# Moving the last window sum of the causal pooling into PSUM and reordering the pooling work of the even layer's in-projection

A Trainium2 kernel in raw Bass, reviewed for correctness before it was run.

## The reference

~~~python
import math
import jax
import jax.numpy as jnp
from jax import lax
import numpy as np
D_MODEL = 1024
BATCH = 1
SEQ = 512
DEPTH = 2
DEC_BATCH = 1
DEC_SEQ = 32
PAST_LEN = 128
CHUNK = 64
N_PAIRS = DEPTH // 2
EPS = 1e-6
NEG_INF = -1e30
ROPE_THETA = 500000.0
HEAD_DIM = 64
ROT_DIM = HEAD_DIM // 4
Q_BLOCK = 128
POOL_WINDOWS = (2, 4, 8, 16)
POOL_GROUP = D_MODEL // 8
D_A = len(POOL_WINDOWS) * POOL_GROUP
POOL_STATE = max(POOL_WINDOWS) - 1
H_B = D_MODEL // 128
HKV_B = 2
GQA_B = H_B // HKV_B
WINDOW = 128
WIN_CHUNKS = WINDOW // CHUNK
D_B = H_B * HEAD_DIM
D_EVEN_IN = D_A + D_B + 2 * HKV_B * HEAD_DIM
H_C = 4
DK_C = 64
DV_C = 128
GATE_RANK = 16
GATE_NORM = 16.0
D_CQK = H_C * DK_C
D_C = H_C * DV_C
H_D = 4
HD_D = 64
D_D = H_D * 2 * HD_D
D_ODD_IN = 2 * D_CQK + 2 * D_C + GATE_RANK + 3 * D_D
D_FF = 2816
CONV_W = 3
kernel_name = 'hybrid_streaming_encoder_step'
def rms_norm(x, w):
    xf = x.astype(jnp.float32)
    y = xf * lax.rsqrt(jnp.mean(xf * xf, axis=-1, keepdims=True) + EPS)
    return (y * w.astype(jnp.float32)).astype(x.dtype)
def rope_partial(x, pos):
    half = ROT_DIM // 2
    inv = jnp.exp(-math.log(ROPE_THETA) * jnp.arange(half, dtype=jnp.float32) * (2.0 / ROT_DIM))
    ang = pos.astype(jnp.float32)[:, None] * inv[None, :]
    shape = (1, pos.shape[0]) + (1,) * (x.ndim - 3) + (half,)
    cos = jnp.cos(ang).reshape(shape)
    sin = jnp.sin(ang).reshape(shape)
    xr = x[..., :ROT_DIM].astype(jnp.float32)
    x1, x2 = xr[..., :half], xr[..., half:]
    rot = jnp.concatenate([x1 * cos - x2 * sin, x2 * cos + x1 * sin], axis=-1)
    return jnp.concatenate([rot.astype(x.dtype), x[..., ROT_DIM:]], axis=-1)
def sink_softmax(s, sink):
    sink = sink.astype(jnp.float32)
    m = jnp.maximum(jnp.max(s, axis=-1, keepdims=True), sink)
    e = jnp.exp(s - m)
    return e / (jnp.sum(e, axis=-1, keepdims=True) + jnp.exp(sink - m))
def pool_mixer(u, prev, pos, w_pool, scale):
    b, l, _ = u.shape
    ext = jnp.concatenate([prev.astype(u.dtype), u], axis=1).astype(jnp.float32)
    csum = jnp.concatenate([jnp.zeros((b, 1, D_A), jnp.float32), jnp.cumsum(ext, axis=1)], axis=1)
    base = POOL_STATE + 1
    outs = []
    for g, w in enumerate(POOL_WINDOWS):
        lo, hi = g * POOL_GROUP, (g + 1) * POOL_GROUP
        total = csum[:, base:base + l, lo:hi] - csum[:, base - w:base - w + l, lo:hi]
        count = jnp.minimum(w, pos + 1).astype(jnp.float32)[None, :, None]
        diff = total / count - ext[:, POOL_STATE:, lo:hi]
        outs.append(jnp.einsum('blc,cd->bld', diff, w_pool[g].astype(jnp.float32)))
    y = jnp.concatenate(outs, axis=-1) * scale.astype(jnp.float32)
    return y.astype(u.dtype), ext[:, -POOL_STATE:].astype(u.dtype)
def swa_prompt(q, k, v, sinks):
    b, s = q.shape[:2]
    nc = s // CHUNK
    scale = HEAD_DIM ** -0.5
    qc = q.reshape(b, nc, CHUNK, HKV_B, GQA_B, HEAD_DIM)
    def banded(t):
        tc = t.reshape(b, nc, CHUNK, HKV_B, HEAD_DIM)
        tp = jnp.concatenate([jnp.zeros((b, WIN_CHUNKS) + tc.shape[2:], t.dtype), tc], axis=1)
        return jnp.concatenate([tp[:, j:j + nc] for j in range(WIN_CHUNKS + 1)], axis=2)
    kb, vb = banded(k), banded(v)
    src_chunk = jnp.arange(nc)[:, None] - WIN_CHUNKS + jnp.repeat(jnp.arange(WIN_CHUNKS + 1), CHUNK)[None, :]
    valid = src_chunk >= 0
    sc = jnp.einsum('bnqhgd,bnkhd->bnhgqk', qc, kb).astype(jnp.float32) * scale
    sc = jnp.where(valid[None, :, None, None, None, :], sc, NEG_INF)
    p = sink_softmax(sc, sinks.reshape(HKV_B, GQA_B)[None, None, :, :, None, None])
    o = jnp.einsum('bnhgqk,bnkhd->bnqhgd', p.astype(v.dtype), vb)
    return o.reshape(b, s, D_B)
def swa_sample(q, k, v, k_cache, v_cache, sinks):
    b, l = q.shape[:2]
    scale = HEAD_DIM ** -0.5
    k_all = jnp.concatenate([k_cache.astype(k.dtype), k], axis=1)
    v_all = jnp.concatenate([v_cache.astype(v.dtype), v], axis=1)
    qg = q.reshape(b, l, HKV_B, GQA_B, HEAD_DIM)
    sc = jnp.einsum('bqhgd,bkhd->bhgqk', qg, k_all).astype(jnp.float32) * scale
    p = sink_softmax(sc, sinks.reshape(HKV_B, GQA_B)[None, :, :, None, None])
    o = jnp.einsum('bhgqk,bkhd->bqhgd', p.astype(v.dtype), v_all).reshape(b, l, D_B)
    rows = k_cache.shape[1]
    return o, k_all[:, -rows:], v_all[:, -rows:]
def even_mixer(h, pos, prompt, pool_prev, swa_k_c, swa_v_c, w_in, w_pool, pool_scale, sinks, w_out):
    b, l, _ = h.shape
    z = h @ w_in
    u, q, k, v = jnp.split(z, [D_A, D_A + D_B, D_A + D_B + HKV_B * HEAD_DIM], axis=-1)
    ya, pool_new = pool_mixer(u, pool_prev, pos, w_pool, pool_scale)
    q = rope_partial(q.reshape(b, l, H_B, HEAD_DIM), pos)
    k = rope_partial(k.reshape(b, l, HKV_B, HEAD_DIM), pos)
    v = v.reshape(b, l, HKV_B, HEAD_DIM)
    if prompt:
        yb = swa_prompt(q, k, v, sinks)
        k_new, v_new = k[:, -WINDOW:], v[:, -WINDOW:]
    else:
        yb, k_new, v_new = swa_sample(q, k, v, swa_k_c, swa_v_c, sinks)
    y = jnp.concatenate([ya, yb], axis=-1) @ w_out
    return y, pool_new, k_new, v_new
def gla_chunked(q, k, v, log_a, s0):
    b, l, h, dk = q.shape
    dv = v.shape[-1]
    blk = min(CHUNK, l)
    n = l // blk
    def split(t):
        return t.reshape(b, n, blk, h, t.shape[-1]).transpose(1, 0, 3, 2, 4)
    causal = jnp.tril(jnp.ones((blk, blk), dtype=bool))
    def step(state, inp):
        qb, kb, vb, gb = inp
        cum = jnp.cumsum(gb, axis=2)
        q_dec = qb * jnp.exp(cum)
        k_dec = kb * jnp.exp(-cum)
        att = jnp.where(causal, jnp.einsum('bhqd,bhkd->bhqk', q_dec, k_dec), 0.0)
        out = jnp.einsum('bhqk,bhkv->bhqv', att, vb) + jnp.einsum('bhqd,bhdv->bhqv', q_dec, state)
        last = cum[:, :, -1:, :]
        new_state = (jnp.exp(last[:, :, 0, :])[..., None] * state
                     + jnp.einsum('bhkd,bhkv->bhdv', kb * jnp.exp(last - cum), vb))
        return new_state, out
    s_fin, o = lax.scan(step, s0, (split(q), split(k), split(v), split(log_a)))
    return o.transpose(1, 0, 3, 2, 4).reshape(b, l, h, dv), s_fin
def diff_prompt(q, k, v, lam):
    b, s = q.shape[:2]
    nb = s // Q_BLOCK
    scale = HD_D ** -0.5
    qb = q.reshape(b, nb, Q_BLOCK, H_D, 2, HD_D).transpose(1, 0, 2, 3, 4, 5)
    key_chunk = jnp.arange(s) // CHUNK
    def one_block(args):
        qi, i = args
        sc = jnp.einsum('bqhcd,bkhcd->bhcqk', qi, k).astype(jnp.float32) * scale
        q_chunk = (i * Q_BLOCK + jnp.arange(Q_BLOCK)) // CHUNK
        mask = key_chunk[None, :] <= q_chunk[:, None]
        p = jax.nn.softmax(jnp.where(mask, sc, NEG_INF), axis=-1)
        a = p[:, :, 0] - lam * p[:, :, 1]
        return jnp.einsum('bhqk,bkhv->bqhv', a.astype(v.dtype), v)
    o = lax.map(one_block, (qb, jnp.arange(nb)))
    return o.transpose(1, 0, 2, 3, 4).reshape(b, s, H_D, 2 * HD_D)
def diff_sample(q, k, v, k_cache, v_cache, lam):
    scale = HD_D ** -0.5
    k_all = jnp.concatenate([k_cache.astype(k.dtype), k], axis=1)
    v_all = jnp.concatenate([v_cache.astype(v.dtype), v], axis=1)
    sc = jnp.einsum('bqhcd,bkhcd->bhcqk', q, k_all).astype(jnp.float32) * scale
    p = jax.nn.softmax(sc, axis=-1)
    a = p[:, :, 0] - lam * p[:, :, 1]
    return jnp.einsum('bhqk,bkhv->bqhv', a.astype(v.dtype), v_all)
def odd_mixer(h, pos, prompt, s_prev, diff_k_c, diff_v_c, w_in, w_gate2, b_gate, gla_norm_w,
              lam_params, diff_norm_w, w_out, lambda_init):
    b, l, _ = h.shape
    f32 = jnp.float32
    z = h @ w_in
    i1 = D_CQK
    i2 = i1 + D_CQK
    i3 = i2 + D_C
    i4 = i3 + D_C
    i5 = i4 + GATE_RANK
    i6 = i5 + D_D
    i7 = i6 + D_D
    cq, ck, cv, cg, cr, dq, dk, dvv = jnp.split(z, [i1, i2, i3, i4, i5, i6, i7], axis=-1)
    log_a = jax.nn.log_sigmoid((cr @ w_gate2 + b_gate).astype(f32)) / GATE_NORM
    qg = cq.reshape(b, l, H_C, DK_C).astype(f32) * (DK_C ** -0.5)
    kg = ck.reshape(b, l, H_C, DK_C).astype(f32)
    vg = cv.reshape(b, l, H_C, DV_C).astype(f32)
    og, s_new = gla_chunked(qg, kg, vg, log_a.reshape(b, l, H_C, DK_C), s_prev.astype(f32))
    og = rms_norm(og, gla_norm_w)
    yc = (og.reshape(b, l, D_C) * jax.nn.silu(cg.astype(f32))).astype(h.dtype)
    q = rope_partial(dq.reshape(b, l, H_D, 2, HD_D), pos)
    k = rope_partial(dk.reshape(b, l, H_D, 2, HD_D), pos)
    v = dvv.reshape(b, l, H_D, 2 * HD_D)
    lp = lam_params.astype(f32)
    lam = jnp.exp(jnp.sum(lp[0] * lp[1])) - jnp.exp(jnp.sum(lp[2] * lp[3])) + lambda_init
    if prompt:
        od = diff_prompt(q, k, v, lam)
    else:
        od = diff_sample(q, k, v, diff_k_c, diff_v_c, lam)
    od = rms_norm(od, diff_norm_w) * (1.0 - lambda_init)
    yd = od.reshape(b, l, D_D).astype(h.dtype)
    y = jnp.concatenate([yc, yd], axis=-1) @ w_out
    return y, s_new.astype(h.dtype), k, v
def conv_ffn(h, conv_prev, w_up, conv_w, conv_b, w_down):
    b, l, _ = h.shape
    gate, val = jnp.split(h @ w_up, 2, axis=-1)
    ext = jnp.concatenate([conv_prev.astype(h.dtype), gate], axis=1)
    conv = conv_b
    for j in range(CONV_W):
        conv = conv + ext[:, j:j + l] * conv_w[j]
    y = (jax.nn.gelu(conv) * val) @ w_down
    return y, ext[:, -(CONV_W - 1):]
def trunk(x, pos, prompt, cache_pool, cache_swa_k, cache_swa_v, state_gla, cache_diff_k, cache_diff_v,
          cache_ffn_conv, norm_mix_w, norm_ffn_w, final_norm_w, even_w_in, pool_w, pool_scale, swa_sinks,
          even_w_out, odd_w_in, gla_w_gate2, gla_b_gate, gla_norm_w, diff_lambda, diff_norm_w, odd_w_out,
          ffn_w_up, ffn_conv_w, ffn_conv_b, ffn_w_down):
    b = x.shape[0]
    pools, swa_ks, swa_vs, glas, diff_ks, diff_vs, ffns = [], [], [], [], [], [], []
    for layer in range(DEPTH):
        p = layer // 2
        h = rms_norm(x, norm_mix_w[layer])
        if layer % 2 == 0:
            pool_prev = jnp.zeros((b, POOL_STATE, D_A), x.dtype) if prompt else cache_pool[p]
            y, pool_new, k_new, v_new = even_mixer(
                h, pos, prompt, pool_prev,
                None if prompt else cache_swa_k[p], None if prompt else cache_swa_v[p],
                even_w_in[p], pool_w[p], pool_scale[p], swa_sinks[p], even_w_out[p])
            pools.append(pool_new)
            swa_ks.append(k_new)
            swa_vs.append(v_new)
        else:
            s_prev = jnp.zeros((b, H_C, DK_C, DV_C), jnp.float32) if prompt else state_gla[p]
            lambda_init = 0.8 - 0.6 * math.exp(-0.3 * layer)
            y, s_new, k_new, v_new = odd_mixer(
                h, pos, prompt, s_prev,
                None if prompt else cache_diff_k[p], None if prompt else cache_diff_v[p],
                odd_w_in[p], gla_w_gate2[p], gla_b_gate[p], gla_norm_w[p], diff_lambda[p],
                diff_norm_w[p], odd_w_out[p], lambda_init)
            glas.append(s_new)
            diff_ks.append(k_new)
            diff_vs.append(v_new)
        x = x + y
        h = rms_norm(x, norm_ffn_w[layer])
        conv_prev = jnp.zeros((b, CONV_W - 1, D_FF), x.dtype) if prompt else cache_ffn_conv[layer]
        y, conv_new = conv_ffn(h, conv_prev, ffn_w_up[layer], ffn_conv_w[layer], ffn_conv_b[layer], ffn_w_down[layer])
        ffns.append(conv_new)
        x = x + y
    return (rms_norm(x, final_norm_w), jnp.stack(pools), jnp.stack(swa_ks), jnp.stack(swa_vs),
            jnp.stack(glas), jnp.stack(diff_ks), jnp.stack(diff_vs), jnp.stack(ffns))
def setup_inputs(seed: int = 0) -> dict:
    key = jax.random.key(seed)
    ks = iter(list(jax.random.split(key, 32)))
    def nrm(shape, scale):
        return scale * jax.random.normal(next(ks), shape, jnp.float32)
    def gain(shape):
        return 1.0 + 0.05 * jax.random.normal(next(ks), shape, jnp.float32)
    swa_rows = min(WINDOW, PAST_LEN)
    return {
        'x_prompt': nrm((BATCH, SEQ, D_MODEL), 1.0),
        'x_sample': nrm((DEC_BATCH, DEC_SEQ, D_MODEL), 1.0),
        'cache_pool': nrm((N_PAIRS, DEC_BATCH, POOL_STATE, D_A), 1.0),
        'cache_swa_k': nrm((N_PAIRS, DEC_BATCH, swa_rows, HKV_B, HEAD_DIM), 1.0),
        'cache_swa_v': nrm((N_PAIRS, DEC_BATCH, swa_rows, HKV_B, HEAD_DIM), 1.0),
        'state_gla': nrm((N_PAIRS, DEC_BATCH, H_C, DK_C, DV_C), 0.5),
        'cache_diff_k': nrm((N_PAIRS, DEC_BATCH, PAST_LEN, H_D, 2, HD_D), 1.0),
        'cache_diff_v': nrm((N_PAIRS, DEC_BATCH, PAST_LEN, H_D, 2 * HD_D), 1.0),
        'cache_ffn_conv': nrm((DEPTH, DEC_BATCH, CONV_W - 1, D_FF), 1.0),
        'norm_mix_w': gain((DEPTH, D_MODEL)),
        'norm_ffn_w': gain((DEPTH, D_MODEL)),
        'final_norm_w': gain((D_MODEL,)),
        'even_w_in': nrm((N_PAIRS, D_MODEL, D_EVEN_IN), D_MODEL ** -0.5),
        'pool_w': nrm((N_PAIRS, len(POOL_WINDOWS), POOL_GROUP, POOL_GROUP), POOL_GROUP ** -0.5),
        'pool_scale': gain((N_PAIRS, D_A)),
        'swa_sinks': nrm((N_PAIRS, H_B), 1.0),
        'even_w_out': nrm((N_PAIRS, D_A + D_B, D_MODEL), (D_A + D_B) ** -0.5),
        'odd_w_in': nrm((N_PAIRS, D_MODEL, D_ODD_IN), D_MODEL ** -0.5),
        'gla_w_gate2': nrm((N_PAIRS, GATE_RANK, D_CQK), GATE_RANK ** -0.5),
        'gla_b_gate': nrm((N_PAIRS, D_CQK), 0.1),
        'gla_norm_w': gain((N_PAIRS, DV_C)),
        'diff_lambda': nrm((N_PAIRS, 4, HD_D), 0.1),
        'diff_norm_w': gain((N_PAIRS, 2 * HD_D)),
        'odd_w_out': nrm((N_PAIRS, D_C + D_D, D_MODEL), (D_C + D_D) ** -0.5),
        'ffn_w_up': nrm((DEPTH, D_MODEL, 2 * D_FF), D_MODEL ** -0.5),
        'ffn_conv_w': nrm((DEPTH, CONV_W, D_FF), 0.5),
        'ffn_conv_b': nrm((DEPTH, D_FF), 0.02),
        'ffn_w_down': nrm((DEPTH, D_FF, D_MODEL), D_FF ** -0.5),
    }
def reference(x_prompt, x_sample, cache_pool, cache_swa_k, cache_swa_v, state_gla, cache_diff_k, cache_diff_v,
              cache_ffn_conv, norm_mix_w, norm_ffn_w, final_norm_w, even_w_in, pool_w, pool_scale, swa_sinks,
              even_w_out, odd_w_in, gla_w_gate2, gla_b_gate, gla_norm_w, diff_lambda, diff_norm_w, odd_w_out,
              ffn_w_up, ffn_conv_w, ffn_conv_b, ffn_w_down):
    weights = (norm_mix_w, norm_ffn_w, final_norm_w, even_w_in, pool_w, pool_scale, swa_sinks, even_w_out,
               odd_w_in, gla_w_gate2, gla_b_gate, gla_norm_w, diff_lambda, diff_norm_w, odd_w_out,
               ffn_w_up, ffn_conv_w, ffn_conv_b, ffn_w_down)
    pos_p = jnp.arange(x_prompt.shape[1])
    pos_s = PAST_LEN + jnp.arange(x_sample.shape[1])
    (y_prompt, new_pool_p, new_swa_k_p, new_swa_v_p, new_gla_p, new_diff_k_p, new_diff_v_p,
     new_ffn_p) = trunk(x_prompt, pos_p, True, None, None, None, None, None, None, None, *weights)
    (y_sample, new_pool_s, new_swa_k_s, new_swa_v_s, new_gla_s, new_diff_k_s, new_diff_v_s,
     new_ffn_s) = trunk(x_sample, pos_s, False, cache_pool, cache_swa_k, cache_swa_v, state_gla,
                        cache_diff_k, cache_diff_v, cache_ffn_conv, *weights)
    return (y_prompt, y_sample,
            new_pool_p, new_swa_k_p, new_swa_v_p, new_gla_p, new_diff_k_p, new_diff_v_p, new_ffn_p,
            new_pool_s, new_swa_k_s, new_swa_v_s, new_gla_s, new_diff_k_s, new_diff_v_s, new_ffn_s)
_drawn_inputs = setup_inputs
def setup_inputs(seed=0):
    import zlib
    import numpy as np
    out = dict(_drawn_inputs(seed))
    spreads = {}
    factors = {'swa_sinks': 8.0, 'gla_norm_w': 3.62, 'diff_norm_w': 3.914, 'ffn_conv_b': 3.719}
    for name, (base, spread) in spreads.items():
        noise = np.random.default_rng([zlib.crc32(name.encode()), seed]).standard_normal(out[name].shape)
        drawn = base * np.exp(spread * noise) if base else spread * noise
        out[name] = jnp.asarray(drawn.astype(out[name].dtype))
    for name, factor in factors.items():
        out[name] = (out[name] * factor).astype(out[name].dtype)
    return out
~~~

## The kernel before

This version passed the check below.

Parts that the change does not touch are left out, as marked.

~~~python
import math
from contextlib import ExitStack
import concourse.bass as bass
import numpy as np
from concourse import mybir
F32 = mybir.dt.float32
F32R = mybir.dt.float32r
BF16 = mybir.dt.bfloat16
ALU = mybir.AluOpType
ACT = mybir.ActivationFunctionType
AX = mybir.AxisListType
P = 128
D, SEQ, SMP, PAST = 1024, 512, 32, 128
T = SEQ + SMP
HALF = T // 2
ONE, TWO = 304, 240
KC = D // P
FF = 2816
FC = FF // P
CHUNK = 64
EPS = 1e-6
NEG = -1e30
LAMBDA_INIT = 0.8 - 0.6 * math.exp(-0.3 * 1)
POOL_W = (2, 4, 8, 16)
PS = 15
UE = PS + SEQ + PS + SMP
GE = 2 + SEQ + 2 + SMP
CO = SEQ + 2 + SMP
KEYS = SEQ + PAST + SMP
THETA, ROT = 500000.0, 16
EVEN_IN, ODD_IN, OUT, UP, DOWN_PARTS = 10, 25, 8, 2 * FC, 3
DOWN = KC * DOWN_PARTS
DOWN_ORDER = [(0, 0), (0, 1), (1, 0), (1, 1), (0, 2), (1, 2)]
S_EVEN_OUT = EVEN_IN
S_UP = [EVEN_IN + OUT, 0]
S_DOWN = [S_UP[0] + UP, 0]
S_ODD_IN = S_DOWN[0] + DOWN
S_ODD_OUT = S_ODD_IN + ODD_IN
S_UP[1] = S_ODD_OUT + OUT
S_DOWN[1] = S_UP[1] + UP
NSLAB = S_DOWN[1] + DOWN
RING, RAW = 4, 2
PIECE = 512
COLS = {}
# ... lines 45 to 50 left out
NCONST = _at
ODD_CHUNKS = ["cr"] + ["cq"] * 2 + ["ck"] * 2 + ["cv"] * 4 + ["dv", "dk"] * 4 + ["dq"] * 4
ODD_PROJ = len(ODD_CHUNKS)
V_KW0, V_ALL = 4, 7
T_STATES = [2, 4, 6, 8, 9]
X_ODD = 3 * KC
NEVEN, NODD, NOUT = 5, 4, 23
PARTNER = [(k + 8) % 16 if k < 16 else k for k in range(32)]
EXP_LN_SET = 6
GLA_SLOT0 = 10
VECTOR_LAST, POOL_LAST = [0, 2, 4, 6, 7], [1, 3, 5]
TILES = [(t * P, P if t < 4 else SMP) for t in range(5)]
def build(nc, io):
    ctx = ExitStack()
    with ctx:
# ... lines 66 to 131 left out
        e_qT = r1("qT", [P, 4, T])
        e_u = r1("u", [P, 4, UE])
        e_wpool = r1("wpool", [P, 4, P])
        e_vc = r1("vc", [P, P])
        e_rope = r1("rope", [P, 2, T])
        e_w = r2("winsum", [P, 2, UE])
        e_diff = r2("diff", [P, 4, T])
        e_wide = r2("wide_sum", [P, 2, UE])
        probs = [r2(f"probs{b}", [P, 1024]) for b in range(2)]
        probsT = [r2(f"probsT{b}", [P, 2, 512]) for b in range(2)]
# ... lines 142 to 181 left out
        psum = ctx.enter_context(nc.psum_tensor("psum", [P, 8, 512], F32))
# ... lines 183 to 190 left out
        def sem(name):
            return ctx.enter_context(nc.semaphore(name))
# ... lines 193 to 205 left out
        act, vec = sem("act"), sem("vec")
        sq_ready, rms_ready, h_hi_done = sem("sq_ready"), sem("rms_ready"), sem("h_hi_done")
        evac = sem("evac")
        silu_in, gated = sem("silu_in"), sem("gated")
# ... lines 210 to 218 left out
        x_upd, x_low = sem("x_upd"), sem("x_low")
        diff_ready = sem("diff_ready")
        wide_sum, wide_diff = sem("wide_sum"), sem("wide_diff")
        y_lo_done = sem("y_lo_done")
        negm, p_norm = sem("negm"), sem("p_norm")
        gate_z, cum_ready, gla_in = sem("gate_z"), sem("cum_ready"), sem("gla_in")
# ... lines 225 to 238 left out
        EU = [(b, c) for b in range(5) for c in range(2)]
        OU = [(b, h) for b in range(5) for h in range(4)]
        POOL_ORDER = [1, 0, 2, 3]
        EVEN_FILL = [(0, 0, 8), (0, 1, 7), (0, 0, 6), (3, 0, 0), (3, 2, 1), (3, 1, 1), (4, 1, 4),
                     (4, 2, 0), (5, 1, 6), (0, 1, 0), (0, 0, 0)]
        EVEN_HALVES = [(m, half) for m in range(KC) for half in range(2)]
        EVEN_COPY_AHEAD = range(6)
# ... lines 246 to 252 left out
        ODD_FILL = [(0, 0, 10), (1, 1, 4), (0, 3, 2), (1, 1, 3), (1, 2, 2), (4, 0, 1), (1, 3, 0), (2, 6, 1),
                    (0, 7, 2), (0, 2, 4), (0, 0, 0), (2, 0, 1), (0, 0, 4), (0, 1, 4), (3, 1, 1), (3, 3, 3),
                    (2, 1, 4), (0, 4, 2), (0, 5, 0), (0, 5, 3), (0, 0, 1)]
        HALVES = [("gate", e, half) for e in range(4) for half in range(2)]
        HALVES += [("out", m, half) for m in range(KC) for half in range(2)]
        HALF_TILES = [(item, k) for item in HALVES for k in range(KC if item[0] == "gate" else 4)]
        COPY_AHEAD = range(2, 20)
# ... lines 260 to 324 left out
        def _(pool):
# ... lines 326 to 344 left out
            def wide_windows():
# ... lines 346 to 350 left out
                for k in range(4):
                    w, dst = 1 << k, e_wide[:, k % 2]
                    lo = 2 * w - 1
                    if k:
                        pool.wait_ge(wide_sum, k)
                    pool.tensor_tensor(dst[:, lo:UE], src[:, lo:UE], src[:, lo - w:UE - w], ALU.add).then_inc(wide_sum, 1)
                    src = dst
                pool.wait_ge(wide_sum, 4)
                dst = e_wide[:, 0]
                pool.tensor_tensor(dst[:, PS:PS + 16], src[:, PS:PS + 16], const("inv_count")[:, 48:64], ALU.mult)
                pool.tensor_scalar(dst[:, PS + 16:UE], src[:, PS + 16:UE], 1.0 / 16, 0.0, ALU.mult, ALU.add).then_inc(wide_sum, 1)
                pool.wait_ge(wide_sum, 5)
                pool.tensor_tensor(e_diff[:, 3, 0:SEQ], dst[:, PS:PS + SEQ], u[:, PS:PS + SEQ], ALU.subtract)
                pool.tensor_tensor(e_diff[:, 3, SEQ:T], dst[:, UE - SMP:UE], u[:, UE - SMP:UE],
                                   ALU.subtract).then_inc(wide_diff, 1)
            for k in range(RING):
# ... lines 367 to 386 left out
            pool.wait_ge(x_weighed, len(POOL_LAST))
            pool.wait_ge(rms_ready, 5)
            for c in POOL_LAST:
                pool.tensor_tensor(x[:, c], x[:, c], rstd[:, :], ALU.mult).then_inc(y_out_pool, 1)
        @block.tensor
        def _(pe):
            def tiles(acc, s, pairs, first, last):
                for n, (kt, xh, xl) in enumerate(pairs):
                    wh = w_hi[:, s % RING, kt * P:(kt + 1) * P]
                    wl = w_lo[:, s % RING, kt * P:(kt + 1) * P]
                    for half in range(2):
                        cols = slice(half * HALF, (half + 1) * HALF)
                        out = psum[:, 2 * acc + half, 0:HALF]
                        pe.matmul(out, wh, xh[:, cols], start=first and n == 0, stop=False)
                        pe.matmul(out, wh, xl[:, cols], start=False, stop=False)
                        ins = pe.matmul(out, wl, xh[:, cols], start=False, stop=last and n == len(pairs) - 1)
                return ins
            def tiles_apart(acc, s, kt, both, first, last):
                wh = w_hi[:, s % RING, kt * P:(kt + 1) * P]
                wl = w_lo[:, s % RING, kt * P:(kt + 1) * P]
                one = psum[:, 2 * acc, 0:ONE]
                two = psum[:, 2 * acc + 1, 0:2 * TWO].rearrange("p (h t) -> p h t", h=2)
                pe.matmul(one, wh, both[:, 0, 0:ONE], start=first, stop=False)
                pe.matmul(one, wh, both[:, 1, 0:ONE], start=False, stop=False)
                pe.matmul(two, wh, both[:, :, ONE:T], start=first, stop=False)
                pe.matmul(one, wl, both[:, 0, 0:ONE], start=False, stop=last)
                return pe.matmul(two[:, 0], wl, both[:, 0, ONE:T], start=False, stop=last)
            def low_rank(acc, s, c):
                wh = w_hi[:, s % RING, c * P:c * P + 48]
                for half in range(2):
                    cols = slice(half * HALF, (half + 1) * HALF)
                    out = psum[0:48, 2 * acc + half, 0:HALF]
                    pe.matmul(out, wh, h_hi[:, c, cols], start=c == 0, stop=False)
                    ins = pe.matmul(out, wh, h_lo[:, c, cols], start=False, stop=c == KC - 1)
                return ins
            def h_tiles(c0, c1):
                return [(c, h_hi[:, c], h_lo[:, c]) for c in range(c0, c1)]
            def total(n, acc):
                pe.wait_ge(sum_add, sums(n + 1))
                for half in range(2):
                    ins = pe.matmul(psum[:, 2 * acc + half, 0:HALF], ones, sumsq[:, half * HALF:(half + 1) * HALF],
                                    start=True, stop=True)
                ins.then_inc(sum_ready, 1)
            def in_projection(n_norm, s0, ev0, chunks, side):
                for n in range(chunks):
                    pe.wait_ge(w_ready, s0 + n + 1)
                    if n >= (2 if n_norm else 3):
                        pe.wait_ge(evac, ev0 + n - 1)
                    ahead = 2 if n_norm and n == 1 else 0
                    if n_norm and n == 0:
                        pe.wait_ge(stacked, 1)
                    for c in range(ahead, KC):
                        if n_norm and n == 0 and c == KC - 2:
                            pe.wait_ge(w_ready, s0 + 2)
                            tiles(in_acc(False, 1), s0 + 1, h_tiles(0, 2), True, False)
                        if n == 0:
                            pe.wait_ge(h_ready, KC * n_norm + c + 1)
                        if n_norm and n == 0:
                            ins = low_rank(in_acc(False, n), s0 + n, c)
                        else:
                            ins = tiles(in_acc(n_norm == 0, n), s0 + n, h_tiles(c, c + 1), c == 0, c == KC - 1)
                        if n_norm == 0 and n == 8 and c == 4:
                            pe.wait_ge(y_lo_done, 2)
                            pool_product(2)
                        if n_norm == 0 and n == 2 and c == 1:
                            total(n_norm, 0)
                    ins.then_inc(slab_done, 1)
                    if n_norm and n == 0:
                        total(n_norm, 0)
                    side(n)
            def out_chunk(s, m, acc, yh, yl, c0):
                pe.wait_ge(w_ready, s + 1)
                part = [(4 * (m % 2) + c, yh[:, c0 + c], yl[:, c0 + c]) for c in range(4)]
                tiles(acc, s, part, True, True).then_inc(slab_done if m % 2 else mid_done, 1)
            def ffn(layer, n_norm, upd0):
                s0, d0, f0 = S_UP[layer], S_DOWN[layer], FC * layer
                def up(i, k, fresh=False):
                    pe.wait_ge(w_ready, RING * i + (s0 + k + 1))
                    if not fresh:
                        pe.wait_ge(val_out if k % 2 else gate_out, 2 * i + (f0 + k // 2 - 1))
                    for c in range(KC):
                        ins = tiles_apart(k, s0 + k, c, h_both[:, :, c], c == 0, c == KC - 1)
                    ins.then_inc(slab_done, 1)
                pe.wait_ge(w_ready, s0 + 2)
                for c in range(KC):
                    pe.wait_ge(h_ready, KC * n_norm + c + 1)
                    for k in range(2):
                        ins = tiles_apart(k, s0 + k, c, h_both[:, :, c], c == 0, c == KC - 1)
                        if c == KC - 1:
                            ins.then_inc(slab_done, 1)
                total(n_norm, 3)
                up(0, 2, fresh=True)
                pe.wait_ge(rms_ready, n_norm + 1)
                up(0, 3, fresh=True)
                with pe.Fori(1, FC // 2) as i:
                    for k in range(RING):
                        up(i, k)
                def down(i, q):
                    for at_, (half, part) in enumerate(DOWN_ORDER):
                        j, k = 2 * q + half, 2 * DOWN_PARTS * q + at_
                        pe.wait_ge(w_ready, 4 * DOWN_PARTS * i + (d0 + k + 1))
                        lo, hi = 8 * part, min(8 * part + 8, FC)
                        if part == 0:
                            pe.wait_ge(x_upd, 4 * i + (upd0 + j - 1))
                            if j < 2:
                                pe.wait_ge(val_out, f0 + FC - 1)
                        for f in range(lo, hi):
                            if j == 0:
                                pe.wait_ge(y_ready, f0 + f + 1)
                            ins = tiles_apart(half, d0 + k, f - lo, y_both[:, :, f], f == 0, f == FC - 1)
                        ins.then_inc(slab_done, 1)
                with pe.Fori(0, 2) as i:
                    for q in range(2):
                        down(i, q)
            pe.wait_ge(in_const, 16)
            pe.wait_ge(setup, 1)
            def pool_product(p):
                g = POOL_ORDER[p]
                if g == 3:
                    pe.wait_ge(wide_diff, 1)
                else:
                    pe.wait_ge(diff_ready, p + 1)
                for half in range(2):
                    ins = pe.matmul(psum[:, 2 + half, 0:HALF], e_wpool[:, g],
                                    e_diff[:, g, half * HALF:(half + 1) * HALF], start=True, stop=True)
                ins.then_inc(side_mm, 1)
            def even_side(n):
                if n == 4:
                    pe.wait_ge(in_even, 16 * NEVEN)
                    pe.wait_ge(evac, 3)
                    pool_product(0)
                if n == 5:
                    pe.wait_ge(evac, 5)
                    pe.wait_ge(rms_ready, 1)
                    for t, (c, w) in enumerate(TILES):
                        ins = pe.transpose(psum[0:w, t // 4, (t % 4) * P:(t % 4 + 1) * P], e_vT[:, c:c + w], ident)
                    ins.then_inc(turned, 1)
                if n == 6:
                    pe.wait_ge(y_lo_done, 1)
                    pool_product(1)
                if n == 8:
                    pe.wait_ge(v_out, 1)
                    even_scores(0)
                    pe.wait_ge(y_lo_done, 3)
                    pool_product(3)
            def even_scores(u):
                b, c = EU[u]
                (q0, nq), (k0, nk), _ = even_block(b)
                if u == 0:
                    pe.wait_ge(evac, 8)
                elif u == 1:
                    pe.wait_ge(evac, EVEN_IN)
                    pe.wait_ge(y_lo_done, 4)
                else:
                    pe.wait_ge(pT_out, u - 1)
                S = s_even(u)
                for j in range(2):
                    for g in range(2):
                        rows = slice(64 * g, 64 * g + 64)
                        ins = pe.matmul(S[0:nq, 2 * g + j, 0:nk], e_qT[rows, 2 * c + j, q0:q0 + nq], e_kT[rows, k0:k0 + nk],
                                        start=True, stop=b == 4)
                        if b == 4 and j == 1:
                            ins.then_inc(s_ready, 1)
                    if b < 4:
                        for g in range(2):
                            rows = slice(64 * g, 64 * g + 64)
                            ins = pe.matmul(S[0:nq, 2 * g + j, nk - CHUNK:nk], mask_q[rows, 0], mask_k[rows],
                                            start=False, stop=b == 0)
                            if b > 0:
                                ins = pe.matmul(S[0:nq, 2 * g + j, 0:CHUNK], mask_q[rows, 1], mask_k[rows],
                                                start=False, stop=True)
                            if j == 1:
                                ins.then_inc(s_ready, 1)
            def even_values(u):
                b, c = EU[u]
                (_, nq), _, runs = even_block(b)
                pe.wait_ge(pT_out, u + 1)
                if c == 0 and b >= 2:
                    pe.wait_ge(y_lo_done, 4 + b - 1)
                for kb, (t, kn) in enumerate(runs):
                    for g in range(2):
                        v = e_vc[0:kn, 64 * g:64 * g + 64] if t == "cache" else e_v[0:kn, t, 64 * g:64 * g + 64]
                        ins = pe.matmul(psum[64 * g:64 * g + 64, 4 + b % 2, 2 * c * nq:2 * (c + 1) * nq], v,
                                        probsT[u % 2][0:kn, kb, 2 * g * nq:2 * (g + 1) * nq],
                                        start=kb == 0, stop=kb == len(runs) - 1)
                ins.then_inc(o_ready, 1)
            def even_turns(u):
                b, _ = EU[u]
                (_, nq), _, runs = even_block(b)
                pr = probs[u % 2][:, :].rearrange("p (h k) -> p h k", h=4)
                for j in range(4):
                    if j % 2 == 0:
                        pe.wait_ge(p_norm, 2 * u + j // 2 + 1)
                    for kb, (_, kn) in enumerate(runs):
                        ins = pe.transpose(psum[0:kn, 2 * (u % 2) + kb, j * nq:(j + 1) * nq],
                                           pr[0:nq, j, kb * P:kb * P + kn], ident[0:nq, 0:nq])
                ins.then_inc(p_turned, 1)
            def even_fill(u, place):
                for n in range(*even_at[u, place]):
                    (m, half), c = EVEN_HALVES[n // 4], n % 4
                    if c == 0:
                        if m == 0:
                            pe.wait_ge(y_lo_done, 4)
                            pe.wait_ge(evac, EVEN_IN - 1)
                        elif m == 1:
# ... lines 592 to 622 left out
            pe.wait_ge(w_ready, s + 1)
            pe.wait_ge(y_lo_done, 4 + 3)
            for half in range(2):
                if half:
                    pe.wait_ge(y_lo_done, 9)
                cols = slice(half * HALF, (half + 1) * HALF)
                for c in range(4):
# ... lines 630 to 727 left out
            def odd_scores(u):
# ... lines 729 to 739 left out
                for c in (1, 0):
                    rows = slice(64 * c, 64 * c + 64)
                    S = psum[0:nq, 2 * (u % 2) + c, 0:nk]
# ... lines 743 to 814 left out
            odd_fill(len(HALF_TILES) - 8, odd_rest[1])
            pe.wait_ge(y_lo_done, 9 + 5)
            for m in range(KC):
                if m:
# ... lines 819 to 829 left out
        def _(ac):
# ... lines 831 to 842 left out
            def rms(n, acc):
# ... lines 844 to 848 left out
                o.wait()
                o(ac.activation(halves(rstd), log, ACT.Exp, scale=-0.5), rms_ready)
                if n == 0:
                    ac.activation(log, log, ACT.Exp, scale=-0.5).then_inc(rstd_apart, 1)
            def load_tables(which):
                nc.scalar.add_instruction(mybir.InstLoadActFuncSet(
                    name=nc.get_next_instruction_name(), engine=mybir.EngineType.Activation,
                    act_func_set_id=which, ins=[], outs=[]))
            def dma(dst, src, s):
                ac.dma_start(dst, src).then_inc(s, 16)
            def ffn(layer, n_norm, upd0):
                s0, d0, f0, g0 = S_UP[layer], S_DOWN[layer], FC * layer, sums(n_norm + 1)
# ... lines 861 to 917 left out
                o.wait()
                o(ac.activation(rstd[:, :], rstd[:, :], ACT.Exp, scale=-0.5), rms_ready)
            def out_norm(n, upd0, early):
                for m in range(KC):
# ... lines 922 to 946 left out
            def even_exp(u):
# ... lines 948 to 952 left out
                S = s_even(u)
# ... lines 954 to 998 left out
            dma(io["pool_new"][:, :, 0], e_u[:, :, SEQ:SEQ + PS], out_done)
            dma(io["pool_new"][:, :, 1], e_u[:, :, UE - PS:UE], out_done)
            out_norm(1, KC, 4)
            ac.wait_ge(out_done, 16 * 7)
# ... lines 1003 to 1009 left out
            rms(2, 0)
            def turned_out(dst, h, count):
                ac.wait_ge(turned, count)
                o(ac.activation(dst[:, 0:4, h * P:(h + 1) * P],
                                psum[:, 0, :].rearrange("p (t f) -> p t f", t=4), ACT.Copy))
                ac.activation(dst[0:SMP, 4, h * P:(h + 1) * P], psum[0:SMP, 1, 0:P], ACT.Copy).then_inc(v_out, 1)
            for n in range(ODD_PROJ):
                if n == 0:
# ... lines 1018 to 1093 left out
            def head_copy(b):
                nq = TILES[b][1]
                ac.wait_ge(o_ready, 10 + 4 * b + 4)
                if b:
                    ac.wait_ge(y_lo_done, 9 + b)
                ac.activation(head_t[:, 0:4 * nq], psum[:, 4, 0:4 * nq], ACT.Copy).then_inc(head_out, 1)
            def head_squares(b):
# ... lines 1101 to 1152 left out
        def _(ve):
# ... lines 1154 to 1169 left out
            def inverse_rms(n):
                ve.wait_ge(rms_ready, n + 1)
            def grouped(dst, acc, gap):
                for src, c, w in pieces(acc):
                    at_ = c + gap + (gap if c >= SEQ else 0)
                    ins = ve.tensor_tensor(dst[:, at_:at_ + w], src, rstd[:, c:c + w], ALU.mult)
                return ins
            def add_out(slab, value, acc, m):
# ... lines 1178 to 1270 left out
                        ve.tensor_tensor(xm[:, 0:ONE], xm[:, 0:ONE], psum[:, acc, 0:ONE], ALU.add).then_inc(x_one, 1)
                        ve.tensor_tensor(xm[:, ONE:T], xm[:, ONE:T], psum[:, acc + 1, 0:TWO], ALU.add).then_inc(x_low, 1)
                    else:
                        ve.tensor_tensor(xm[:, ONE:T], xm[:, ONE:T], psum[:, acc + 1, 0:TWO], ALU.add).then_inc(x_low, 1)
                        ve.tensor_tensor(xm[:, 0:ONE], xm[:, 0:ONE], psum[:, acc, 0:ONE], ALU.add)
                    ve.wait_ge(x_low, 4 * i + (KC * layer + j + 1))
                    settle(ve)
                    ve.tensor_tensor(xm[:, ONE:T], xm[:, ONE:T], psum[:, acc + 1, TWO:2 * TWO],
                                     ALU.add).then_inc(x_upd, 1)
                    if n_norm < 3:
                        norm_low(j, n_norm + 1, i)
                    if n_norm < 3 or 4 * i + j < KC - 1:
                        ve.wait_ge(sum_add, 4 * i + (sums(n_norm + 1) + j))
                        add_square(j, n_norm + 1, i)
                if n_norm < 3:
                    with ve.Fori(0, 2) as i:
                        for j in range(4):
                            down(i, j)
                else:
                    for m in range(KC):
                        down(m // 4, m % 4)
            o(ve.memset(mask_q[:, :, :], 0.0))
            o(ve.memset(mask_k[:, :], 0.0))
            o.wait()
            for r in (0, 64):
                o(ve.memset(mask_q[r:r + 1, 0, 0:CHUNK], 1.0))
                o(ve.memset(mask_q[r:r + 1, 1, CHUNK:P], 1.0))
                o(ve.memset(mask_k[r:r + 1, :], NEG))
            o(ve.memset(e_u[:, :, 0:PS], 0.0))
            ve.nop().then_inc(setup, 1)
            for c in range(KC):
                norm_low(c, 0)
            ve.wait_ge(sq_ready, KC)
            o(ve.tensor_tensor(first_sq[:, 0:4], first_sq[:, 0:4], first_sq[:, 4:8], ALU.add))
            o.wait()
            o(ve.tensor_tensor(first_sq[:, 0:2], first_sq[:, 0:2], first_sq[:, 2:4], ALU.add))
            o.wait()
            ve.tensor_tensor(sumsq[:, :], first_sq[:, 0], first_sq[:, 1], ALU.add).then_inc(sum_add, 1)
            inverse_rms(0)
            def scale_rope(rope, scale):
                for k in range(2):
                    o(ve.tensor_tensor(halves(rope[:, k]), halves(rope[:, k]), scale, ALU.mult))
            def rotate(acc, z, rope, kT, qT_dst):
                o(ve.tensor_tensor(halves(z), pair(acc), halves(rope[:, 0]), ALU.mult))
                o.wait()
                o(ve.stream_shuffle(pair(acc), pair(acc), PARTNER))
                o.wait()
                o(ve.tensor_tensor(pair(acc), pair(acc), halves(rope[:, 1]), ALU.mult))
                o.wait()
                if kT is None:
                    o(ve.tensor_tensor(halves(qT_dst), pair(acc), halves(z), ALU.add), evac)
                else:
                    for src, c, w in pieces(acc):
                        at_ = c + (PAST if c >= SEQ else 0)
                        ins = ve.tensor_tensor(kT[:, at_:at_ + w], src, z[:, c:c + w], ALU.add)
                    o(ins, evac)
            def pool_windows(g):
                u, w = e_u[:, g], 1
                src, k = u, 0
                while w < POOL_W[g]:
                    dst = e_w[:, k % 2]
                    lo = 2 * w - 1
                    o.wait()
                    o(ve.tensor_tensor(dst[:, lo:UE], src[:, lo:UE], src[:, lo - w:UE - w], ALU.add))
                    src, w, k = dst, 2 * w, k + 1
                o.wait()
                o(ve.scalar_tensor_tensor(e_diff[:, g, 0:SEQ], src[:, PS:PS + SEQ], 1.0 / w, u[:, PS:PS + SEQ],
                                          ALU.mult, ALU.subtract))
                o(ve.scalar_tensor_tensor(e_diff[:, g, SEQ:T], src[:, UE - SMP:UE], 1.0 / w, u[:, UE - SMP:UE],
                                          ALU.mult, ALU.subtract))
                o.wait()
                o(ve.tensor_tensor(e_diff[:, g, 0:16], src[:, PS:PS + 16],
                                   const("inv_count")[:, 16 * g:16 * g + 16], ALU.mult))
                o.wait()
                o(ve.tensor_tensor(e_diff[:, g, 0:16], e_diff[:, g, 0:16], u[:, PS:PS + 16], ALU.subtract),
                  diff_ready)
            def pooled_low(p):
                g = POOL_ORDER[p]
                ve.wait_ge(y_hi_done, p + 1)
                o(ve.scalar_tensor_tensor(halves(y_lo[:, g]), pair(1), const("pool_scale")[:, g:g + 1],
                                          halves(y_hi[:, g]).bitcast(F32), ALU.mult, ALU.subtract), y_lo_done)
            def even_in(n):
                acc = in_acc(True, n)
                ve.wait_ge(slab_done, n + 1)
                if n < 4:
                    o(grouped(e_u[:, 3 - n], acc, PS), evac)
                elif n == 4:
                    o(ve.tensor_tensor(halves(e_vT), pair(acc), halves(rstd), ALU.mult), evac)
                else:
                    o.wait()
                    rotate(acc, ez[:, n % 2], e_rope, e_kT if n == 5 else None, e_qT[:, max(n - 6, 0)])
            def even_max(u):
                b, c = EU[u]
                (_, nq), (_, nk), _ = even_block(b)
                sm = small[0:nq, u % 2]
                sinks = neg_sinks[0:nq, :].rearrange("p (g c j) -> p g c j", g=2, c=2)[:, :, c]
                ve.wait_ge(s_ready, 2 * u + 2)
                o(ve.tensor_reduce(sm[:, 0:4], s_even(u)[0:nq, :, 0:nk], AX.X, ALU.max))
                o.wait()
                o(ve.scalar_tensor_tensor(sm[:, 4:8].rearrange("p (g j) -> p g j", g=2),
                                          sm[:, 0:4].rearrange("p (g j) -> p g j", g=2), -0.125, sinks, ALU.mult, ALU.min))
                o.wait()
                o(ve.tensor_tensor(sm[:, 12:16].rearrange("p (g j) -> p g j", g=2),
                                   sm[:, 4:8].rearrange("p (g j) -> p g j", g=2), sinks, ALU.subtract), negm)
            def even_normalise(u):
                b, _ = EU[u]
                (_, nq), (_, nk), _ = even_block(b)
                sm = small[0:nq, u % 2]
                inv = sm[:, 20:24]
                ve.wait_ge(e_ready, u + 1)
                o(ve.tensor_tensor(inv, sm[:, 8:12], sm[:, 16:20], ALU.add))
                o.wait()
                o(ve.reciprocal(inv, inv))
                o.wait()
                for j in (0, 2):
                    pr = probs[u % 2][0:nq, :].rearrange("p (h k) -> p h k", h=4)[:, j:j + 2, 0:nk]
                    o(ve.tensor_tensor(pr, pr, inv[:, j:j + 2].unsqueeze(2).broadcast_to([nq, 2, nk]), ALU.mult), p_norm)
            def even_low(b):
                (q0, nq), _, _ = even_block(b)
                ve.wait_ge(y_hi_done, 4 + b + 1)
                o(ve.tensor_tensor(h_lo[:, 4:8, q0:q0 + nq], psum[:, 4 + b % 2, 0:4 * nq].rearrange("p (j q) -> p j q", j=4),
                                   h_hi[:, 4:8, q0:q0 + nq].bitcast(F32), ALU.subtract), y_lo_done)
            def even_add(u, place):
                for m, half in even_end[u, place]:
                    cols = slice(half * HALF, (half + 1) * HALF)
                    if half == 0:
                        ve.wait_ge(even_half_done, m + 1)
                    else:
                        ve.wait_ge(slab_done if m % 2 else mid_done, (S_EVEN_OUT if m % 2 else 0) + m // 2 + 1)
                    ve.tensor_tensor(x[:, m, cols], x[:, m, cols], psum[:, (6 if m else 4) + half, 0:HALF],
                                     ALU.add).then_inc(x_upd if half else even_x_half, 1)
            for n in range(3):
                even_in(n)
            o(ve.tensor_scalar(neg_sinks[:, :], const("sinks"), -1.0, None, ALU.mult))
            ve.wait_ge(in_even, 16 * NEVEN)
            pool_windows(1)
            even_in(3)
            ve.wait_ge(rstd_apart, 1)
            scale_rope(e_rope, pair(0))
            even_in(4)
            pool_windows(0)
            even_in(5)
            pooled_low(0)
            even_in(6)
            pooled_low(1)
            pool_windows(2)
            even_in(7)
            pooled_low(2)
            even_max(0)
            even_in(8)
            even_normalise(0)
            pooled_low(3)
            even_in(9)
            even_add(-1, 2)
            even_max(1)
            for u, (b, c) in enumerate(EU):
                if u:
                    even_add(u - 1, 2)
                even_add(u, 0)
                if u + 1 < len(EU):
                    even_normalise(u + 1)
                even_add(u, 1)
                if u + 2 < len(EU):
                    even_max(u + 2)
                if c == 0 and b >= 1:
                    even_low(b - 1)
            even_add(9, 2)
            even_low(4)
            clear_sum(1)
            o.wait()
            out_norm(S_EVEN_OUT, 0, 1, 4, 0)
            ve.wait_ge(out_done, 16 * 7)
            ffn(0, 1, 2 * KC)
            inverse_rms(2)
            ve.wait_ge(in_odd, 16 * NODD)
            lp = o_lp[:, :].rearrange("p (a b d) -> p a b d", a=2, b=2)
            o(ve.tensor_tensor(lp[:, :, 0], lp[:, :, 0], lp[:, :, 1], ALU.mult))
            o.wait()
            o(ve.tensor_reduce(lam[:, 0:2], lp[:, :, 0], AX.X, ALU.add), lam_sum)
            o(ve.tensor_scalar(dnorm[:, :], const("diff_norm"), 1.0 - LAMBDA_INIT, None, ALU.mult))
            ve.wait_ge(lam_exp, 1)
            o(ve.tensor_tensor(lam[:, 4:5], lam[:, 2:3], lam[:, 3:4], ALU.subtract))
            o.wait()
            o(ve.tensor_scalar(lam[:, 5:6], lam[:, 4:5], LAMBDA_INIT, None, ALU.add))
            state_n = [0]
            for n, kind in enumerate(ODD_CHUNKS):
                acc = 2 + n % 2
                src = pair(acc)
                ve.wait_ge(slab_done, S_ODD_IN + n + 1)
                if kind == "cr":
                    o(ve.tensor_tensor(halves(o_cr[0:48, :]), src[0:48], halves(rstd[0:48, :]), ALU.mult), evac)
                elif kind == "cq":
                    o(ve.scalar_tensor_tensor(halves(o_q[:, n - 1]), src, 0.125, halves(rstd), ALU.mult, ALU.mult), evac)
                elif kind == "ck":
                    o(ve.tensor_tensor(halves(o_k[:, n - 3]), src, halves(rstd), ALU.mult), evac)
                elif kind in ("cv", "dv"):
                    if n >= 7:
                        ve.wait_ge(turned, n - 5 if n < 10 else 6 + (n - 11) // 2)
                    o(ve.tensor_tensor(halves(oz[:, n % 2]), src, halves(rstd), ALU.mult), evac)
                if n == 5:
                    scale_rope(o_rope, halves(rstd))
                if n == 1:
                    o.wait()
                    o(ve.memset(resets, 1.0))
# ... lines 1475 to 1581 left out
            def head_low(b):
                q0, nq = TILES[b]
                ve.wait_ge(y_hi_done, 9 + b + 1)
                o(ve.tensor_tensor(d_lo[:, :, q0:q0 + nq], head_t[:, 0:4 * nq].rearrange("p (h q) -> p h q", h=4),
                                   d_hi[:, :, q0:q0 + nq].bitcast(F32), ALU.subtract), y_lo_done)
            def half_out(item):
                kind, m, half = item
# ... lines 1589 to 1647 left out
_INS = {"x": (P, KC, T), "weights": (NSLAB, P, 1024), "consts": (P, NCONST), "pool_w": (P, 4, P),
        "swa_v": (P, P), "rope": (P, 2, T), "swa_k": (P, P), "pool_past": (P, 4, PS), "gate_w": (48, 256),
        "lambda": (P, 256), "state": (P, 256), "diff_k": (P, 4, P), "diff_v": (P, 512)}
_OUTS = {"y": (P, KC * T), "pool_new": (P, 4, 2, PS), "swa_v_new": (2, P, P), "swa_k_new": (P, 2, P),
         "state_new": (P, 2, 256), "diff_k_new": (P, 4, T), "diff_v_new": (T, 512), "tails": (P, 2, FC, 4)}
def lay_out(i):
# ... lines 1654 to 1710 left out
    put("eps", EPS)
    put("inv_count", np.concatenate([1.0 / np.minimum(g, np.arange(16) + 1) for g in POOL_W]))
    out["consts"] = c
    out["pool_w"] = np.ascontiguousarray(f["pool_w"][0].transpose(1, 0, 2))
# ... lines 1715 to 1747 left out
def kernel(**inputs):
# ... lines 1749 to 1752 left out
    io = {n: nc.dram_tensor(f"in_{n}", s, F32, kind="ExternalInput").ap() for n, s in _INS.items()}
    io |= {n: nc.dram_tensor(f"out_{n}", s, F32, kind="ExternalOutput").ap() for n, s in _OUTS.items()}
# ... lines 1755 to 1758 left out
~~~

## The change

The change speeds up the pooling branch that runs beside the even layer's input projection. The last doubling step of each window sum on the vector engine now goes to idle PSUM banks: banks 0 and 1 for group 0, banks 2 and 3 for groups 1 and 2. Groups 0 and 2 are summed earlier in the vector stream. The third pooling product moves from the middle of chunk 8 to the side slot after chunk 7, and the transposes of V wait on `diff_ready` so that banks 0 and 1 are free.

~~~diff
--- before.py
+++ after.py
@@ -444,11 +444,8 @@
                         if n_norm and n == 0:
                             ins = low_rank(in_acc(False, n), s0 + n, c)
                         else:
                             ins = tiles(in_acc(n_norm == 0, n), s0 + n, h_tiles(c, c + 1), c == 0, c == KC - 1)
-                        if n_norm == 0 and n == 8 and c == 4:
-                            pe.wait_ge(y_lo_done, 2)
-                            pool_product(2)
                         if n_norm == 0 and n == 2 and c == 1:
                             total(n_norm, 0)
                     ins.then_inc(slab_done, 1)
                     if n_norm and n == 0:
@@ -516,15 +513,18 @@
                     pe.wait_ge(evac, 3)
                     pool_product(0)
                 if n == 5:
                     pe.wait_ge(evac, 5)
-                    pe.wait_ge(rms_ready, 1)
+                    pe.wait_ge(diff_ready, 2)
                     for t, (c, w) in enumerate(TILES):
                         ins = pe.transpose(psum[0:w, t // 4, (t % 4) * P:(t % 4 + 1) * P], e_vT[:, c:c + w], ident)
                     ins.then_inc(turned, 1)
                 if n == 6:
                     pe.wait_ge(y_lo_done, 1)
                     pool_product(1)
+                if n == 7:
+                    pe.wait_ge(y_lo_done, 2)
+                    pool_product(2)
                 if n == 8:
                     pe.wait_ge(v_out, 1)
                     even_scores(0)
                     pe.wait_ge(y_lo_done, 3)
@@ -1325,11 +1325,13 @@
                         ins = ve.tensor_tensor(kT[:, at_:at_ + w], src, z[:, c:c + w], ALU.add)
                     o(ins, evac)
             def pool_windows(g):
                 u, w = e_u[:, g], 1
+                widest = psum[:, 2:4, :] if g else psum[:, 0:2, :]
+                widest = widest.rearrange("p b t -> p (b t)")[:, 0:UE]
                 src, k = u, 0
                 while w < POOL_W[g]:
-                    dst = e_w[:, k % 2]
+                    dst = e_w[:, k % 2] if 2 * w < POOL_W[g] else widest
                     lo = 2 * w - 1
                     o.wait()
                     o(ve.tensor_tensor(dst[:, lo:UE], src[:, lo:UE], src[:, lo - w:UE - w], ALU.add))
                     src, w, k = dst, 2 * w, k + 1
@@ -1406,15 +1408,15 @@
             pool_windows(1)
             even_in(3)
             ve.wait_ge(rstd_apart, 1)
             scale_rope(e_rope, pair(0))
+            pool_windows(0)
             even_in(4)
-            pool_windows(0)
+            pooled_low(0)
+            pool_windows(2)
             even_in(5)
-            pooled_low(0)
             even_in(6)
             pooled_low(1)
-            pool_windows(2)
             even_in(7)
             pooled_low(2)
             even_max(0)
             even_in(8)
~~~

## The check

The check is the build for the chip, then a run in the instruction-level simulator with its race detector on. The run must end, and the outputs must be finite and agree with the reference within bounds. The ways it can end:

A. it passes
B. a data race: two accesses to the same memory (SBUF, PSUM or DRAM) that nothing orders, a PSUM bank conflict among them
C. a semaphore race: a wait that different increments can meet, or an increment or clear that is not ordered with a wait and can change what the wait sees
D. deadlock or hang: instructions wait on each other for ever, whether the build finds the cycle, the simulator stops, or the run times out
E. NaN or inf turns up in an output or on the way
F. wrong values: finite, but they differ from the reference by more than the check allows
G. a read of memory that was never written or still holds another tile's data, or an access out of bounds
H. the build refuses the kernel: no space, an operand or instruction that the hardware rules do not allow, or a check of the builder such as low-precision accumulation
I. the chip stops the program with an error

## The review, before the run

**Bank map.** `total(n_norm, 0)` and the V transposes use banks 0 and 1. `pool_product` and `pair(1)` use banks 2 and 3. The `in_acc` definition is not shown. The `evac` 3 wait before `pool_product(0)` implies that chunk 2 sits in banks 2 and 3 and later chunks in banks 4 to 7.

**Group 1, banks 2 and 3: safe.** `pool_windows(1)` follows `even_in(2)`, which waited for `slab_done` 3 and was the last reader of chunk 2. The next writer is `pool_product(0)`, which waits for `diff_ready` 1. That increment is on the last op, after an `o.wait()` that covers the PSUM reads.

**Group 0, banks 0 and 1: safe.** The vector engine waits for `rstd_apart` 1. `scale_rope(e_rope, pair(0))` is drained by the `o.wait()` at the top of the window loop. The transposes wait for `pe.wait_ge(diff_ready, 2)`. Dropping the `rms_ready` wait costs nothing, because the vector engine already waited on ACT before that increment.

**Group 2, banks 2 and 3: the least trusted place.** The new vector order is `even_in(4)`, `pooled_low(0)`, `pool_windows(2)`, `even_in(5)`, `even_in(6)`, `pooled_low(1)`.
- Start: `pooled_low(0)` waited for `y_hi_done` 1, so ACT has finished with product 0. The first write of `widest` is properly ordered.
- End: the next PE write to these banks is `pool_product(1)` in `even_side(6)`.
- Its waits are `y_lo_done` 1, raised before `pool_windows(2)` begins, and `diff_ready` p + 1 = 2, raised by `pool_windows(0)`. The end of `pool_windows(2)` is `diff_ready` 3.
- Chunk 6 waits for `evac` n − 1 = 5, which is `even_in(4)`, also before `pool_windows(2)`. `evac` 6, from `even_in(5)`, would suffice, but chunk 7 waits for it and `side(6)` runs before chunk 7.
- `w_ready` 7 concerns weight slabs, and nothing shown ties it to this vector work.

No shown wait therefore orders the vector engine's write and reads of `widest` for group 2 before the matmuls of `pool_product(1)`. Those matmuls write columns 0:272 of banks 2 and 3. The window sum fills all of bank 2 and columns 0:62 of bank 3, so the bytes overlap as well as the banks. The Trainium skill's PSUM page says that simultaneous TensorE and VectorE access to one bank and quadrant is an error which the hardware does not arbitrate.

In time, PE still has chunk 5, the transposes and chunk 6 to run, so the sums are probably finished first and the values right. A detector that follows semaphores still sees unordered accesses. In the old code group 2 lived in `e_w`, so `y_lo_done` 1 was enough.

**Product 2 at side 7: safe.** It waits for `y_lo_done` 2 and `diff_ready` 3.

**Deadlock: none found.** `pooled_low(0)` needs product 0 at side 4, which needs `evac` 3 and `diff_ready` 1. `even_in(5)` needs chunk 5, which needs `evac` 4. `pooled_low(1)` needs side 6, which needs `y_lo_done` 1. `pooled_low(2)` needs side 7, and `even_max(0)` comes after it.

**Operands: legal.** Only the last step targets PSUM, so its inputs are `e_u` or `e_w` in SBUF. The later `scalar_tensor_tensor` has one PSUM input. `widest` is fp32, 574 of 1024 contiguous columns; `pair(acc)` already spans two banks.

**Uninitialised reads: none.** The last `lo` is 1, 3 or 7, and reads start at `PS` = 15.

**Numerics: same.** The same fp32 additions run in the same order.

Chances: A 13%, B 76%, C 2%, D 3%, E 1%, F 2%, G 1%, H 2%, I 0%.

Forecast: B

## The result

The version failed with a data race.

~~~text
PsumBankConflict: PSUM bank conflict (core 0): PE WRITE(psum) and the earlier DVE READ(psum) both use PSUM bank 2, partitions 0-31, and nothing orders them: the earlier instruction is DVE instruction #54 and engine PE is only synchronized with DVE instructions through #48. Two engines may not access one 2048-byte PSUM bank within the same 32-partition quadrant at the same time, reads included and whether or not their bytes overlap (here partitions 0-127 on DVE and 0-127 on PE): the bank is one single-ported RAM per partition and the hardware does not arbitrate. On trn2 the NEFF runs to completion and NRT reports TRAINIUM_NC_ERROR_TYPE_PSUM_COLLISION (NRT_EXEC_COMPLETED_WITH_ERR, code 1004), a colliding read can return corrupted data and a colliding Activation or DVE write is mostly dropped; measured for every pairing of a PE write, an Activation read or write and a DVE read or write in one block, clean across quadrants and across banks. Order the two with a semaphore wait, or put them on different banks. (neuron-cc's scheduler fences such pairs, in a pass concourse does not run; Tile serializes the accesses to each PSUM bank.)
Prior Instruction I-6666 : DVE TensorTensor wait:S[vec]>=28 out=[dt.float32@even_diff_82_set+1088:[[2176, 128], [1, 16]]] in=[dt.float32@psum_set+1039:[[4096, 128], [1, 16]], dt.float32@consts_62_set+737:[[769, 128], [1, 16]]] op=AluOpType.mult  update:S[vec]++1
Current Instruction I-813 :  PE Matmult wait:S[diff_ready]>=2 out=[dt.float32@psum_set+1024:[[4096, 128], [1, 272]]] in=[dt.float32@even_diff_82_set:[[2176, 128], [1, 272]], dt.float32@even_wpool_78_set:[[512, 128], [1, 128]]] start_tensor_calc=True stop_tensor_calc=True tile_size=(128, 128) tile_position=(0, 0) 
~~~

## The repair

A later version passed the same check. Against the failing version:

~~~diff
--- before.py
+++ after.py
@@ -514,18 +514,19 @@
                     pool_product(0)
                 if n == 5:
                     pe.wait_ge(evac, 5)
                     pe.wait_ge(diff_ready, 2)
                     for t, (c, w) in enumerate(TILES):
                         ins = pe.transpose(psum[0:w, t // 4, (t % 4) * P:(t % 4 + 1) * P], e_vT[:, c:c + w], ident)
                     ins.then_inc(turned, 1)
                 if n == 6:
                     pe.wait_ge(y_lo_done, 1)
+                    pe.wait_ge(diff_ready, 3)
                     pool_product(1)
                 if n == 7:
                     pe.wait_ge(y_lo_done, 2)
                     pool_product(2)
                 if n == 8:
                     pe.wait_ge(v_out, 1)
                     even_scores(0)
                     pe.wait_ge(y_lo_done, 3)
                     pool_product(3)
~~~

## Why

**The fault.** In the failing version the widest sum of `pool_windows(2)` lies in `psum[:, 2:4, :]`. `pool_product(1)` writes `psum[:, 2 + half, 0:HALF]`, the same two banks, and nothing makes PE wait until the vector engine has finished there.

The relevant vector order is `pool_windows(1)`, `pool_windows(0)`, `even_in(4)`, `pooled_low(0)`, `pool_windows(2)`, `even_in(5)`. Each `pool_windows` raises `diff_ready` once, on its last op, so 1 stands for group 1, 2 for group 0 and 3 for group 2.

`pool_product(1)` runs in the `n == 6` branch of `even_side`. The waits in the printed code that order it against the vector engine are:
- `pe.wait_ge(y_lo_done, 1)`, met by `pooled_low(0)`.
- `pe.wait_ge(diff_ready, p + 1)`, which is 2, met by `pool_windows(0)`.
- The `evac` wait of chunk 6, value n − 1 = 5, met by `even_in(4)`.

All three are met before `pool_windows(2)` starts. `evac` 6, from `even_in(5)`, would cover group 2, but PE waits for it only at chunk 7, after the side work of chunk 6.

**The message.** The PE matmul waits for `S[diff_ready]>=2`, reads `even_diff_82_set` from offset 0 (group 0, which is `POOL_ORDER[1]`) and writes `psum_set+1024`, the start of bank 2. That is the first half of `pool_product(1)`.

The vector instruction is a multiply that writes `even_diff_82_set+1088`, which is 2 × 544 and so group 2. It reads `psum_set+1039`, which is 1024 + `PS`. It is the `inv_count` multiply of `pool_windows(2)`, the last op of that group that reads PSUM.

Group 2 has window 8, so three additions and two `scalar_tensor_tensor` ops come before the multiply. With waits carried on the instructions, as `wait:S[vec]>=28` is here, the multiply is the sixth vector instruction after `pooled_low(0)`. That fits #54 against "only synchronized with DVE instructions through #48", with #48 as `pooled_low(0)`.

Before the change group 2's sums lived in `e_w`, in SBUF, so `y_lo_done` 1 and `diff_ready` 2 were enough for this product. The old vector order also put `pool_windows(2)` after `pooled_low(1)`, which uses the result of product 1. The change moved the last sum to PSUM and put `pool_windows(2)` before `pooled_low(1)`, so nothing orders it against `pool_product(1)` any more. The wait stayed as it was.

**The repair.** It is one line, `pe.wait_ge(diff_ready, 3)`, before `pool_product(1)`. `diff_ready` 3 is raised by the final subtract of `pool_windows(2)`. An `o.wait()` stands between the multiply and that subtract, so the multiply and every earlier use of banks 2 and 3 for this group are complete when PE passes.

This is a cure: the two accesses now have a semaphore order, and the version passed the same check. It closes no cycle: `pool_windows(2)` follows `pooled_low(0)`, which depends on product 0, issued in the side slot of chunk 4.

The wait for 3 inside `pool_product(2)` is redundant on PE, and already was, since chunk 7 waits for `evac` 6. So was the wait for 2 inside `pool_product(1)`, since the side slot of chunk 5 waits for the same value. Neither does harm. The diff's other lines are context. The rest of the original change, such as group 0 in banks 0 and 1, group 1 in banks 2 and 3, and product 2 in the side slot of chunk 7, remains in the version that passed.

**Not settled.** The message shows a missing order. It does not show that the two accesses overlapped in simulated time, nor that any value was wrong. What the added wait costs PE is not shown either.

## On a chip

It would do harm on a chip whenever the matmul and the vector op overlap in time: the Trainium skill's page "PSUM — Partial Sum Buffer" reports that such a pair on one bank and quadrant raises `PSUM_COLLISION` (status 1004), with most colliding reads wrong, and that the hardware neither arbitrates nor stalls. If PE came earlier still, the code shows that its matmuls would overwrite columns 0:272 of banks 2 and 3, where sums not yet read would lie. Whether the two overlap in practice is not shown; chunk 5, the transposes and chunk 6 stand between `pool_product(0)` and `pool_product(1)` on PE.

## The review in hindsight

The review named the fault and chose the right letter. The deciding step was to list each wait in front of `pool_product(1)` and translate it into the vector call that meets it: `y_lo_done` 1, `diff_ready` 2 and `evac` 5 all come before `pool_windows(2)`, while that group ends at `diff_ready` 3. Seeing that `evac` 6 would have been enough but arrives one chunk too late closed another way out. The value 3 it named is the one the repair waits for.

One small slip: it says the window sum "fills all of bank 2". For group 2 the last `lo` is 7, so columns 0 to 6 are not written. The overlap argument does not depend on this.

Its remark that the values are probably right rests on timing and is not settled by the run.

## What to carry to other kernels

When a temporary moves from SBUF into PSUM banks that another engine also uses, list that engine's accesses to those banks before and after the new use, reads included, and translate each wait in between into the exact instruction that raises it. A wait that was enough for the old buffer may be met before the new use even begins. When work is reordered across a semaphore that counts completions, recount which value stands for which piece of work. Long work on the other engine in between is not an order: check that the next user of the bank waits for a semaphore that is raised once the last access to it has completed.
